# A change to a kernel

A Trainium2 kernel in raw Bass. Each change is traced through the code before it is run; then its result is given, and at the end why.

## The inputs

From the reference program:

~~~python
D_MODEL = 1024
BATCH = 1
SEQ = 512
DEPTH = 1
EPS = 1e-6
CONV_WIDTH = D_MODEL
CONV_K = 3
GDN_HEADS = 8
GDN_DK = 128
GDN_DV = 128
GDN_CONV_K = 4
GDN_CHUNK = 64
GDN_QK = GDN_HEADS * GDN_DK
GDN_VW = GDN_HEADS * GDN_DV
D_FF = 256 * ((8 * D_MODEL // 3 + 255) // 256)
FFN_CONV_K = 3
IN_SPLITS = (CONV_WIDTH, CONV_WIDTH, CONV_WIDTH, GDN_QK, GDN_QK, GDN_VW, GDN_VW, GDN_HEADS, GDN_HEADS, D_MODEL, D_MODEL)
IN_WIDTH = sum(IN_SPLITS)
CHUNK = 64
HEAD_DIM = 64
POOL_WINDOWS = (2, 4, 8, 16)
POOL_WIDTH = D_MODEL // 4
POOL_GROUP = POOL_WIDTH // len(POOL_WINDOWS)
DSA_WIDTH = 3 * D_MODEL // 8
DSA_HEADS = DSA_WIDTH // HEAD_DIM
FOX_WIDTH = 3 * D_MODEL // 8
FOX_HEADS = FOX_WIDTH // HEAD_DIM
MIX_WIDTH = POOL_WIDTH + DSA_WIDTH + FOX_WIDTH
IDX_HEADS = 8
IDX_DIM = 32
DSA_TOPK_MAX = 256
DSA_QBLOCK = 32
FOX_QBLOCK = 128
RMS_EPS = 1e-6
IN_COLS = 2 * POOL_WIDTH + 4 * DSA_WIDTH + IDX_HEADS * IDX_DIM + IDX_DIM + IDX_HEADS + 4 * FOX_WIDTH + FOX_HEADS
def setup_inputs(seed=0):
    out = dict(first_inputs(seed))
    for name, value in second_inputs(seed + 1).items():
        if name != "x":
            out[name + "_2"] = value
    return out
def setup_inputs(seed=0):
    import zlib
    import numpy as np
    out = dict(_drawn_inputs(seed))
    spreads = {}
    factors = {'gdn_norm_g': 7.622, 'norm_ffn_g': 3.721, 'norm_g_2': 5.373, 'final_g_2': 2.808}
    for name, (base, spread) in spreads.items():
        noise = np.random.default_rng([zlib.crc32(name.encode()), seed]).standard_normal(out[name].shape)
        drawn = base * np.exp(spread * noise) if base else spread * noise
        out[name] = __import__('jax').numpy.asarray(drawn.astype(out[name].dtype))
    for name, factor in factors.items():
        out[name] = (out[name] * factor).astype(out[name].dtype)
    return out
~~~

## The kernel

This version passes the check below. Parts that the changes do not touch are left out, as marked.

~~~python
from contextlib import ExitStack
import concourse.bass as bass
from concourse import mybir
P = 128
F32 = mybir.dt.float32
F32R = mybir.dt.float32r
ALU = mybir.AluOpType
ACT = mybir.ActivationFunctionType
AX_X = mybir.AxisListType.X
ds = bass.ds
T = 512
TC = T // P
D = 1024
KD = D // P
HEADS = 8
FF = 2816
FB = FF // P
# ... lines 18 to 23 left out
H_HI, H_LO = 0, KD
YA_HI, YA_LO = 2 * KD, 3 * KD
YB_HI, YB_LO = 4 * KD, 5 * KD
MIX_HI, MIX_LO = 2 * KD, 3 * KD
# ... lines 28 to 36 stand in the diff
R_MIX_G = 0
R_CONV_A = 8
R_CONV_G = 32
R_FFN_G = 128
R_CONV_F = 136
R_FIN_G = R_CONV_F + 3 * 2 * FB
R_G2 = R_FIN_G + 8
R_PSC = R_G2 + 8
R_GDN_G = R_PSC + 2
R_END = R_GDN_G + 1
PAR_DMAS = 13
HX = 6
GROUPS = HX
IDX_HEADS = 8
TOPK = 128
FILL, TAKEN = -3.0e38, -3.3e38
B_PV, B_PG, B_DQ, B_DK, B_DV, B_DG, B_IQ = 0, 256, 512, 896, 1280, 1664, 2048
B_IK, B_IW, B_FQ, B_FK, B_FV, B_FG, B_FF = 2304, 2336, 2344, 2728, 3112, 3496, 3880
# ... lines 55 to 62 stand in the diff
W_ORDER = (5, 6, 7, 2, 3, 4, 0, 1)
B = 32
# ... lines 65 to 103 stand in the diff
                todo.setdefault(start + 4 * c + 5 + t % 2, []).append((0, ("t", c, t)))
                todo.setdefault(start + 4 * c, []).append((3, ("s", c, t)))
# ... lines 106 to 112 stand in the diff
            todo.setdefault(first[b] + n, []).append((6, ("window", b)))
    for b in range(2):
        todo.setdefault(4 * last - 4 + b, []).append((4, ("pool", b)))
# ... lines 116 to 122 stand in the diff
    return 2 * TC * (t // 2) + 2 * c + t % 2
class Steps:
    def __init__(self, eng, sem):
        self.eng, self.sem, self.base, self.n = eng, sem, 0, 0
# ... lines 127 to 135 left out
def hybrid_block_kernel(nc, x, norm_mix_g, w_in, conv_a_w, gdn_conv_w, gdn_A_log, gdn_dt_bias, gdn_norm_g,
                        w_a_out, w_b_out, w_o, norm_ffn_g, w_up, ffn_conv_w, w_down, norm_final_g,
                        w_in_2, norm_g_2, pool_w_2, pool_scale_2, fox_bf_2, w_out_2, final_g_2, out):
    with ExitStack() as ctx:
        def sb(name, shape, dt=F32):
            return ctx.enter_context(nc.sbuf_tensor(name, shape, dt))
        def sem(name):
            return ctx.enter_context(nc.semaphore(name))
        S = sb("S", [P, P])
# ... lines 145 to 159 left out
        par = sb("par", [P, R_END])
# ... lines 161 to 175 left out
        act_a = sb("act_a", [P, SLOTS_A, T], F32R)
        xT = sb("xT", [P, KD, T])
        gate = sb("gate", [P, KD, T])
        qc = sb("qc", [P, T])
        kc = sb("kc", [P, T])
        vc = sb("vc", [P, T])
        cx = sb("cx", [P, T])
        ca = sb("ca", [P, T])
        zs = sb("zs", [P, T])
        Kt = sb("Kt", [P, TC, P])
        Vt = sb("Vt", [P, TC, P])
        KT = sb("KT", [P, TC, P])
        QT = sb("QT", [P, TC, P])
        dec = sb("dec", [P, TC, P])
        LT = sb("LT", [P, TC, P])
        AT = sb("AT", [P, TC, P])
# ... lines 192 to 194 left out
        ob = sb("ob", [P, TC, P])
# ... lines 196 to 202 left out
        vraw = sb("vraw", [P, T])
        pw = sb("pw", [P, 2, P])
        gfin = sb("gfin", [P, D])
        wk = sb("wk", [P, D])
# ... lines 207 to 215 left out
        def flat(t):
            return t[:].rearrange("p c j -> p (c j)")
        def ring(g, what):
            return gate[:, 4 * (g % 2) + what, :]
        vt = (Kt, Vt)
        iq = (flat(KT), flat(QT))
        ik4 = flat(dec)
        iwff = Ui
        relu = (flat(Yb), zs[:])
        prob = (qc[:], kc[:], flat(Yb), zs[:])
        sg = (vc, cx)
        ot = ca
        pTs = ([pT[:, j, :] for j in range(TC)], [flat(Ui), flat(Ti), ob[:].rearrange("p c j -> p (c j)"), pT_odd[:]])
        pvb = flat(KT)
        wins = ((flat(QT), flat(dec)), (flat(LT), flat(AT)))
        gb = ctx.enter_context(nc.psum_tensor("gb", [P, 4, T], F32))
        gd = ctx.enter_context(nc.psum_tensor("gd", [P, 4, T], F32))
# ... lines 233 to 240 stand in the diff
            return ap.unsqueeze(1).to_broadcast([P, TC, P])
        def row_at(m):
            at = TC * (m * (E - 1) - m * (m - 1) // 2)
            return flat(Ti)[:, at:at + TC * (E - 1 - m)].rearrange("p (c i) -> p c i", c=TC)
        def rows(b, n=1):
            return slice(b * B, b * B + n * B)
# ... lines 247 to 252 left out
        unit_done = sem("unit_done")
# ... lines 254 to 258 left out
        dve_order = sem("dve_order")
# ... lines 260 to 272 left out
        hn_hi = sem("hn_hi")
        h_ready = sem("h_ready")
# ... lines 275 to 341 left out
        mix_hi = sem("mix_hi")
        mix_lo = sem("mix_lo")
# ... lines 344 to 353 stand in the diff
        up_silu = sem("up_silu")
        up_ready = sem("up_ready")
        up_hi = sem("up_hi")
        up_lo = sem("up_lo")
        iw_extra = sem("iw_extra")
        late_landed = sem("late_landed")
# ... lines 360 to 366 stand in the diff
        f_ready = sem("f_ready")
        f_cum = sem("f_cum")
        f_tok = sem("f_tok")
        f_turned = sem("f_turned")
        f_rows = sem("f_rows")
# ... lines 372 to 376 left out
        v_turn_done = sem("v_turn_done")
        v_ready = sem("v_ready")
        s_done = sem("s_done")
# ... lines 380 to 385 left out
        ot_ready = sem("ot_ready")
        m_hi = sem("m_hi")
        m_lo = sem("m_lo")
        win_ready = sem("win_ready")
# ... lines 390 to 405 left out
        N_DN = [N_UP[0] + 2 * FF_CUT[0], 0]
        N_UP[1] = N_DN[0] + 2 * KD
# ... lines 408 to 414 stand in the diff
        R_UP = [R_D + KD, R_D + KD + FF_CUT[0] + KD]
        R_DN = [R_UP[0] + FF_CUT[0], R_UP[1] + FF_CUT[1]]
# ... lines 417 to 419 left out
        def _(sp):
            def load(n, i, src, k=KD):
                if not isinstance(n, int) or n >= 4:
                    sp.wait_ge(split_ready, n - 3)
                dst = raw[:, i % 4, 0:k * P].rearrange("p (k n) -> p k n", k=k)
                sp.dma_start(dst, src).then_inc(raw_landed[i % 4], 16)
# ... lines 426 to 443 left out
            for src, at, n in ((gdn_A_log, 0, 8), (gdn_dt_bias, 8, 8), (fox_bf_2, 16, 6)):
                sp.dma_start(rows8[:, at:at + n], src.to_broadcast([P, n])).then_inc(par_landed, 16)
# ... lines 446 to 483 left out
            for u, (what, g, c) in enumerate(Z_UNITS):
                n = N_Z + u
                if what == "thin":
                    sp.wait_ge(split_ready, n - 3)
                    dst = raw[:, n % 4, :].rearrange("p (k n) -> p k n", k=KD)
# ... lines 489 to 509 left out
        def _(pe):
            def unit(n, i, b, k0, rhs_hi, rhs_lo, kn=KD, first=True, last=True, parts=1, ready=None, high=None):
                pe.wait_ge(split_ready, n + 1)
                todo = []
                for k in range(kn):
                    hi = whi[:, i % 2, k * P:k * P + P]
                    lo = wlo[:, i % 2, k * P:k * P + P]
                    a, c = slot(rhs_hi + k0 + k), slot(rhs_lo + k0 + k)
                    todo += [(hi, a), (lo, a), (hi, c)]
                each = len(todo) // parts
                for m, (l, r) in enumerate(todo):
                    if high and m % 3 == 0:
                        pe.wait_ge(high[0], high[1] + m // 3 + 1)
                    if ready and m % 3 == (2 if high else 0):
                        pe.wait_ge(ready[0], ready[1] + m // 3 + 1)
                    ins = pe.matmul(gb[:, b, :], l, r, start=(first and m == 0), stop=(last and m == len(todo) - 1))
                    if m == len(todo) - 1:
                        ins.then_inc(unit_done, 1)
                    if (m + 1) % each == 0:
                        yield
# ... lines 530 to 680 left out
            def head(h, peeled):
                for s in range(8):
                    if peeled and s == 0:
                        continue
                    if s >= 4:
                        free, count = ((conv_done, 3 * h + 1), (conv_done, 3 * h + 2), (conv_done, 3 * h + 3),
# ... lines 687 to 739 left out
            def down(f, i):
                kh = FF_CUT[f] // 2
                for q in range(2):
                    pe.wait_ge(out_read, 2 * i + (R_DN[f] + q - 1))
                    for s in range(2):
                        if s == 0:
                            pe.wait_ge(up_lo, f * FF_CUT[0] + kh)
                        whole(N_DN[f] + 4 * i + 2 * q + s, N_DN[f] + 2 * q + s, q,
                              s * kh, FF_HI, FF_LO, kn=kh, first=(s == 0), last=(s == 1),
                              ready=(up_lo, f * FF_CUT[0] + kh) if q == 0 and s == 1 else None)
            def ups(f, i, opening):
                for q in range(2):
                    for s in range(2):
# ... lines 753 to 759 left out
                        u = unit(N_UP[f] + 4 * i + 2 * q + s, N_UP[f] + 2 * q + s, 2 * q + s, 0, H_HI, H_LO, parts=4,
                                 ready=(h_ready, KD) if first else None, high=(hn_hi, KD) if first else None)
                        for m in range(4):
                            next(u)
                            if first and m == 1:
# ... lines 765 to 767 left out
                                norm_sum(ca[:], False, True).then_inc(xsq_used, 1)
# ... lines 769 to 779 left out
            def third_sums():
                pe.wait_ge(sq_added, 3 * (KD - 2))
                norm_sum(zs[:], True, False)
                norm_sum(flat(Kt), True, False, 2)
                pe.wait_ge(xsq_ready, 4 * KD - 1)
                norm_sum(ca[:], False, True).then_inc(xsq_used, 1)
                pe.wait_ge(xsq_ready, 4 * KD)
                norm_sum(flat(QT), False, True, 2).then_inc(xsq_used, 1)
            def beside(e):
                what = e[0]
# ... lines 790 to 796 stand in the diff
                elif what == "cum_f":
                    pe.wait_ge(f_ready, 1)
                    pe.matmul(gd[:, 3, 0:HX * TC], triu[:], sm[:, 0, 0:HX * TC], start=True, stop=False)
                    pe.matmul(gd[:, 3, 0:HX * TC], ones[:], sm[:, 1, 0:HX * TC], start=False, stop=True).then_inc(f_cum, 1)
                elif what == "turn_f":
                    pe.wait_ge(f_tok, 1)
                    for c in range(TC):
                        ins = pe.transpose(gd[0:HX, 2, c * P:c * P + P], sm[:, 2, c * HX:c * HX + HX], ident[:])
# ... lines 805 to 816 stand in the diff
                              start=True, stop=True).then_inc(score_done, 1)
                elif what == "turn_v":
                    g = e[1]
                    pe.wait_ge(z_read, V_READ[g])
                    if g == 0:
                        pe.wait_ge(f_rows, 1)
                        pe.wait_ge(pT_ready, 2)
                    else:
                        pe.wait_ge(pT_ready, TC * 2 * g + (TC if g == GROUPS - 1 else 2))
                    for c in range(TC):
                        ins = pe.transpose(gd[:, 2, c * P:c * P + P], vraw[:, c * P:c * P + P], ident[:])
                    ins.then_inc(v_turn_done, 1)
                elif what == "s":
# ... lines 830 to 837 stand in the diff
                            pe.wait_ge(relu_ready, (TC - 1) * IDX_HEADS - 1 + t)
                    n = pair_step(c, t)
                    if n >= 2:
                        pe.wait_ge(exp_ready, n - 1)
                    q = ring(g, i if g < 3 else 0)
                    r = slice(0, P) if g < 3 else slice(64 * i, 64 * i + 64)
                    pe.matmul(gd[:, i, 0:(c + 1) * P], q[r, c * P:c * P + P], ring(g, 2 + i)[r, 0:(c + 1) * P],
                              start=True, stop=True).then_inc(s_done, 1)
                elif what == "t":
                    _, c, t = e
                    n = pair_step(c, t)
                    pe.wait_ge(p_ready, n + 1)
                    if n == 0:
                        pe.wait_ge(f_rows, 1)
                    if n >= 1:
                        pe.wait_ge(pT_ready, n)
                    pe.wait_ge(v_ready, t // 2 + (0 if c < (2 if t >= 2 * GROUPS - 2 else 1) else 1))
# ... lines 855 to 857 left out
                elif what == "pv":
# ... lines 859 to 861 left out
                    if g:
                        pe.wait_ge(ot_ready, g)
                    for j in range(TC):
                        for i in range(2):
                            ins = pe.matmul(gd[64 * i:64 * i + 64, 3, j * P:T], vt[g % 2][:, j, 64 * i:64 * i + 64],
                                            pTs[i][j][:, j * P:T], start=(j == 0), stop=(j == TC - 1))
                            if j == TC - 1:
                                ins.then_inc(pv_done, 1)
                elif what == "pool":
# ... lines 871 to 887 stand in the diff
                        third_sums()
                    for e in plan.get((u, m), ()):
                        beside(e)
                for _ in p:
                    pass
            for e in plan[(len(Z_UNITS), 0)]:
# ... lines 894 to 898 left out
            for c in (2, 3, 1, 0):
                pe.wait_ge(*((ot_ready, GROUPS + 2), (ot_ready, GROUPS + 2), (exp_ready, TC * 2 * GROUPS),
                             (ot_ready, GROUPS))[c])
                for half in range(2):
                    for j in range(4):
                        pe.matmul(place(c, half)[:, j * P:j * P + P], xT[:, 4 * half + j, c * P:c * P + P], ident[:],
                                  start=(j == 0), stop=False, skip_group_check=True)
            for i, k in enumerate(W_ORDER):
                n = N_W + i
# ... lines 908 to 915 stand in the diff
                        for m, (l, r) in enumerate(((hi, wh), (lo, wh), (hi, wl))):
                            ins = pe.matmul(place(c, half), l, r, start=False, stop=(i == KD - 1 and m == 2),
# ... lines 918 to 920 left out
                    elif c == TC - 1:
                        ins.then_inc(unit_done, 1)
        @block.scalar
        def _(sc):
            def split(n, i, k=KD):
                sc.wait_ge(raw_landed[i % 4], (n + 4 - i % 4) * 4)
                if not isinstance(n, int) or n >= 2:
                    sc.wait_ge(unit_done, n - 1)
                sc.activation(whi[:, i % 2, 0:k * P], raw[:, i % 4, 0:k * P], ACT.Copy).then_inc(hi_ready, 1)
            def norm_square(dst, src, gain=1.0):
                sc.activation(dst, src, ACT.Square, scale=gain).then_inc(xsq_ready, 1)
            def norm_split(done):
                for k in range(KD):
                    sc.wait_ge(hn_ready, KD * done + k + 1)
                    sc.activation(act_a[:, H_HI + k, :], (qc, kc, vc)[k % 3][:], ACT.Copy).then_inc(hn_hi, 1)
            for k in range(KD):
                sc.wait_ge(x_turned, k + 1)
                sc.activation(xT[:, k, :], gd[:, 2 + k % 2, :], ACT.Copy).then_inc(xT_ready, 1)
# ... lines 939 to 945 left out
            sc.wait_ge(unit_done, 1)
            sc.activation(flat(ob), gb[:, 3, :], ACT.Copy).then_inc(ab_ready, 1)
# ... lines 948 to 957 left out
            def step(g, h):
# ... lines 959 to 989 left out
                elif 19 <= g <= 29:
# ... lines 991 to 995 left out
                    elif what == 1:
                        sc.wait_ge(vn_done, 4 * h + c + 1)
                        if c < TC - 1:
                            sc.activation(vd[:], gd[:, 3, 0:P], ACT.Copy,
                                          scale=rr[:, R_BKD, c:c + 1]).then_inc(vd_ready, 1)
# ... lines 1001 to 1008 left out
            def first_half(h, s):
                sc.wait_ge(unit_done, N_B + 8 * h + s + 1)
                if s < 3:
                    if s == 0:
                        sc.wait_ge(taps_ready, h + 1)
                    sc.activation((qc, kc, vc)[s][:], gb[:, s, :], ACT.Copy,
                                  scale=hw[:, 4 * s + 3:4 * s + 4]).then_inc(tap_first, 1)
# ... lines 1016 to 1026 left out
            def second_half(h, s):
                if s < 3:
# ... lines 1029 to 1032 left out
                    dst = (flat(QT), flat(KT), vc[:])[s]
# ... lines 1034 to 1081 left out
            with sc.Fori(0, KD // 2) as i:
                for q in range(2):
# ... lines 1084 to 1087 left out
                    sc.activation(act_a[:, ds(2 * i + (MIX_HI + q), 1), :].rearrange("p a t -> p (a t)"), (qc, kc)[q][:],
                                  ACT.Copy, scale=0.5).then_inc(mix_hi, 1)
                    split(N_C2 + 4 * i + 2 * q + 3, N_C2 + 2 * q + 3)
            for j in range(KD):
# ... lines 1092 to 1094 left out
                sc.activation(act_a[:, H_HI + j, :], xT[:, j, :], ACT.Copy,
                              scale=par[:, R_FFN_G + j:R_FFN_G + j + 1]).then_inc(hn_hi, 1)
# ... lines 1097 to 1101 left out
            sc.activation(flat(Vt), gd[:, 1, :], ACT.Copy).then_inc(xrf_kept, 1)
            for f in range(2):
                with sc.Fori(0, FF_CUT[f] // 2) as i:
                    for q in range(2):
                        for s in range(2):
# ... lines 1107 to 1109 left out
                            dst = ((qc, kc), (vc, cx))[q][s]
                            sc.activation(dst[:], scaled[s], ACT.Copy,
                                          scale=par[:, ds(2 * i + (R_CONV_F + 2 * 2 * FB + s * FB + f * FF_CUT[0] + q), 1)]
                                          ).then_inc(up_first, 1)
                            if s == 0:
                                sc.wait_ge(up_conv, j + 1)
                                sc.activation(dst[:], dst[:], ACT.Silu).then_inc(up_silu, 1)
                            else:
                                sc.wait_ge(up_ready, j + 1)
                                sc.activation(act_a[:, ds(2 * i + (FF_HI + q), 1), :].rearrange("p a t -> p (a t)"),
                                              (qc, vc)[q][:], ACT.Copy).then_inc(up_hi, 1)
# ... lines 1121 to 1124 left out
                else:
                    for j in range(KD):
# ... lines 1127 to 1129 left out
                        sc.activation(act_a[:, H_HI + j, :], xT[:, j, :], ACT.Copy,
                                      scale=par[:, R_G2 + j:R_G2 + j + 1]).then_inc(hn_hi, 1)
                        if j >= 3:
                            sc.wait_ge(sq_added, KD - 2 + 2 * (j - 2))
                        norm_square((cx, ca)[j % 2][:] if j else zs[:], xT[:, j, :])
                        norm_square(flat((KT, QT)[j % 2]) if j else flat(Kt), xT[:, j, :],
                                    par[:, R_FIN_G + j:R_FIN_G + j + 1])
# ... lines 1137 to 1193 stand in the diff
                elif what == "turn_f":
                    sc.wait_ge(f_turned, 1)
                    sc.activation(frow[:, 0, :], gd[0:HX, 2, :], ACT.Copy)
                    sc.activation(frow[:, 1, :], gd[0:HX, 2, :], ACT.Copy, scale=-1.0).then_inc(f_rows, 1)
                elif what == "score":
                    _, n, c, h = e
# ... lines 1200 to 1203 left out
                elif what == "turn_v":
                    g = e[1]
                    sc.wait_ge(v_turn_done, g + 1)
                    if g >= 2:
                        sc.wait_ge(pv_done, 2 * (g - 1))
                    sc.activation(flat(vt[g % 2]), gd[:, 2, :], ACT.Copy).then_inc(v_ready, 1)
                elif what == "s":
                    _, c, t = e
# ... lines 1212 to 1221 left out
                elif what == "t":
                    _, c, t = e
# ... lines 1224 to 1227 left out
                    if t % 2 == 0:
                        sc.activation(pT[:, 0:c + 1, c * P:c * P + P],
                                      gd[:, 2, 0:(c + 1) * P].rearrange("p (j q) -> p j q", q=P), ACT.Copy).then_inc(pT_ready, 1)
# ... lines 1231 to 1252 left out
            for c in range(TC):
# ... lines 1254 to 1256 left out
                src = gb[:, 2 * c:2 * c + 2, :] if c < 2 else gd[:, 2 * c - 4:2 * c - 2, :]
# ... lines 1258 to 1260 left out
        def _(dve):
# ... lines 1262 to 1574 left out
            for f in range(2):
                with dve.Fori(0, FF_CUT[f] // 2) as i:
                    own.enter(i, 4)
                    for q in range(2):
                        for s in range(2):
                            j = 2 * i + (f * FF_CUT[0] + q)
                            dst = ((qc, kc), (vc, cx))[q][s]
                            dve.wait_ge(unit_done, N_UP[f] + 4 * i + 2 * q + s + 1)
                            dve.tensor_tensor(scaled[s], gb[:, 2 * q + s, :], flat(Vt), ALU.mult).then_inc(up_scaled, 1)
# ... lines 1584 to 1593 left out
                            if s == 1:
# ... lines 1595 to 1597 left out
                                dve.tensor_tensor(g[:], g[:], dst[:], ALU.mult).then_inc(up_ready, 1)
                                dve.wait_ge(up_hi, j + 1)
                                dve.tensor_tensor(act_b[:, ds(2 * i + (FF_LO - SLOTS_A + q), 1), :].rearrange("p a t -> p (a t)"), g[:],
                                                  act_a[:, ds(2 * i + (FF_HI + q), 1), :].rearrange("p a t -> p (a t)").bitcast(F32),
                                                  ALU.subtract).then_inc(up_lo, 1)
                own.leave(FF_CUT[f] // 2)
                def down(i, q, last=False):
                    split(N_DN[f] + 4 * i + 2 * q + 2, N_DN[f] + 2 * q + 2)
                    dve.wait_ge(unit_done, N_DN[f] + 4 * i + 2 * q + 2)
                    xj = xT[:, ds(2 * i + q, 1), :].rearrange("p a t -> p (a t)")
                    dve.tensor_tensor(xj, xj, gb[:, q, :], ALU.add).then_inc(out_read, 1)
# ... lines 1609 to 1614 left out
                else:
                    for j in range(KD):
                        down(j // 2, j % 2, last=j == KD - 1)
                        dve.wait_ge(hn_hi, 2 * KD + j + 1)
                        dve.scalar_tensor_tensor(act_a[:, H_LO + j, :], xT[:, j, :], par[:, R_G2 + j:R_G2 + j + 1],
                                                 act_a[:, H_HI + j, :].bitcast(F32),
                                                 ALU.mult, ALU.subtract).then_inc(h_ready, 1)
# ... lines 1622 to 1624 left out
            split(N_Z + 1, N_Z + 1)
            dve.wait_ge(xsq_used, KD + 3)
            sum_positions(2, Kt)
# ... lines 1628 to 1641 stand in the diff
                    dve.tensor_scalar(col(8, IDX_HEADS), t[:, :, B_IW - B_IK:B_IW - B_IK + IDX_HEADS], float(IDX_HEADS) ** -0.5, None, ALU.mult)
                    link(dve.tensor_tensor(col(4, HX), t[:, :, P - HX:P],
# ... lines 1644 to 1647 left out
                elif what == "log_f":
# ... lines 1649 to 1664 left out
                elif what == "score":
                    _, n, c, h = e
# ... lines 1667 to 1679 left out
                elif what == "round":
                    _, r, c = e
# ... lines 1682 to 1686 left out
                elif what == "s":
                    _, c, t = e
# ... lines 1689 to 1697 left out
                    dve.wait_ge(s_done, n + 1)
                    dve.tensor_tensor_reduce(gd[:, t % 2, 0:w], gd[:, t % 2, 0:w], bias, -1.0, -MASKED, ALU.add,
                                             ALU.min, small[:, 8 + k:9 + k]).then_inc(max_ready, 1)
                elif what == "weigh":
                    _, c, t = e
# ... lines 1703 to 1708 left out
                elif what == "window":
                    next(pool_windows[e[1]])
# ... lines 1711 to 1717 stand in the diff
                elif what == "low":
# ... lines 1719 to 1746 stand in the diff
                for dst in wins[g] * (1 + g):
                    link(dve.tensor_copy(dst[:, 0:have], src[:, 0:have]))
                    link(dve.tensor_tensor(dst[:, have:T], src[:, have:T], src[:, 0:T - have], ALU.add))
                    src, have = dst, 2 * have
                    yield
                res = wins[g][0]
                for rows, win in zip((slice(0, 64), slice(64, P)), wins[g]):
# ... lines 1754 to 1756 left out
                    ins = dve.tensor_tensor(res[rows, 0:16], res[rows, 0:16], pvb[rows, 0:16], ALU.subtract)
                    if rows.start == 0:
                        link(ins)
                        yield
                ins.then_inc(win_ready, 1)
                yield
# ... lines 1763 to 1769 stand in the diff
                low(GROUPS + b, b)
            for u in range(len(Z_UNITS)):
# ... lines 1772 to 1781 stand in the diff
                pool_out(b)
            for i in range(1, KD):
                split(N_W + i, N_W + i)
            dve.wait_ge(late_landed, 16 * 5)
            for c in range(TC):
                dve.wait_ge(orr, c + 1)
                src = gb[:, 2 * c:2 * c + 2, :] if c < 2 else gd[:, 2 * c - 4:2 * c - 2, :]
# ... lines 1789 to 1791 left out
        def _(pool):
# ... lines 1793 to 1805 left out
            pool.memset(flat(Y3), 0.0).then_inc(zeros_ready, 1)
# ... lines 1807 to 1812 left out
            def model_norm(norm):
                pool.wait_ge(xss_ready, norm + 1)
                pool.tensor_tensor(rr[:, 4, :], rr[:, 0, :], mhalf[:], ALU.pow).then_inc(xr_ready, 1)
            model_norm(0)
            def head_a(h):
# ... lines 1818 to 1822 left out
                for m in range(E - 1):
# ... lines 1824 to 1828 left out
                    pool.tensor_tensor(Ue[:, :, m + 1:E], Ue[:, :, m + 1:E], elt[:, :, 0:n],
                                       ALU.subtract).then_inc(el_done, 1)
# ... lines 1831 to 1846 left out
            for j in range(1, KD - 1):
# ... lines 1848 to 1850 left out
                pool.tensor_tensor(zs[:], zs[:], (cx, ca)[j % 2][:], ALU.add).then_inc(sq_added, 1)
# ... lines 1852 to 1861 left out
            for g in range(2):
                for i in range(2):
                    rows = slice(64 * i, 64 * i + 64)
# ... lines 1865 to 1880 left out
            keep(cbias[:, T - P:T], cbias[:, T - P:T], [[-1, P]], 0, 1, fill=NEG)
            link(pool.memset(selb[:, 0:P], 0.0))
            pool.memset(selb[0:64, 64:P], NEG).then_inc(pads_ready, 1)
            def decay_rows(g):
                for i in range(2):
                    r = 64 - 64 * i
# ... lines 1887 to 1904 stand in the diff
                pool.tensor_tensor(wlo[:, n % 2, :], raw[:, n % 4, :], whi[:, n % 2, :].bitcast(F32),
                                   ALU.subtract).then_inc(split_ready, 1)
                k = n - (N_Z + 13)
                if 0 <= k < KD:
                    link(pool.tensor_scalar(xT[:, k, :], xT[:, k, :], par[:, R_FIN_G + k:R_FIN_G + k + 1], None, ALU.mult))
                    pool.tensor_tensor(xT[:, k, :], xT[:, k, :], final_row, ALU.mult).then_inc(xT_norm, 1)
# ... lines 1911 to 1917 left out
def kernel(**inputs):
# ... lines 1919 to 1924 left out
    for name in _INS:
        a = _np.ascontiguousarray(inputs[name])
        arrays[f"in_{name}_dram"] = a
        args.append(nc.dram_tensor(f"in_{name}_dram", a.shape, _mybir.dt.from_np(a.dtype), kind="ExternalInput").ap())
    args.append(nc.dram_tensor("out_0_dram", (1, T, D), F32, kind="ExternalOutput").ap())
# ... lines 1930 to 1932 left out
~~~

## The check

Each version is built for the chip and then run in the instruction-level simulator with its race detector on. The run must end, and the outputs must be finite and agree with the reference within bounds. A version can fail by a data race, a semaphore race, a deadlock, NaN or inf, wrong values, a read of memory that it has not written, or a refusal by the build. The simulator fills memory that was never written with NaN and refuses most reads of bytes that still belong to an earlier tile.

## Change 1, to the kernel above

~~~diff
--- before.py
+++ after.py
@@ -28,9 +28,6 @@
 FF_CUT = (12, 10)
 FF_HI, FF_LO = 2 * KD, 4 * KD
 SLOTS_A = 4 * KD
-Z_HI, Z_LO = 2 * KD, 3 * KD
-OUT_HI, OUT_LO = 0, KD
-RAW_UNITS = 4
 C_G, C_NEGE, C_E, C_BETA, C_BKD, C_EL = (TC * i for i in range(6))
 N_COL = 6 * TC
 N_TAP = 3 * 4 + 3
@@ -55,8 +52,7 @@
 B_END = B_FF + HX
 SEL_AT = [P * c * (c + 1) // 2 for c in range(TC + 1)]
 Z_UNITS = ([("thin", 0, 0), ("iq", 0, B_IQ), ("iq", 1, B_IQ + P)]
-           + [(w, 0, c) for w, c in (("k", B_FK), ("q", B_FQ), ("v", B_FV), ("g", B_FG))]
-           + [(w, g, c + g * P) for g in range(1, 3) for w, c in (("q", B_FQ), ("k", B_FK), ("v", B_FV), ("g", B_FG))]
+           + [(w, g, c + g * P) for g in range(3) for w, c in (("k", B_FK), ("q", B_FQ), ("v", B_FV), ("g", B_FG))]
            + [(w, g + 3, c + g * P) for g in range(2) for w, c in (("q", B_DQ), ("k", B_DK), ("v", B_DV), ("g", B_DG))]
            + [("q", 5, B_DQ + 2 * P), ("k", 5, B_DK + 2 * P)] + [("pv", b, B_PV + b * P) for b in range(2)]
            + [("v", 5, B_DV + 2 * P), ("g", 5, B_DG + 2 * P)] + [("pg", b, B_PG + b * P) for b in range(2)])
@@ -65,39 +61,28 @@
 E = 16
 R_B2, R_KLEN, R_BKD = 3, 2, 7
 MASKED = -3.0e38
-def readers():
-    n = {"act": 0, "dve": 0}
-    out = []
-    for what, _, _ in Z_UNITS:
-        who = "dve" if what in ("k", "iq", "thin") else "act"
-        n[who] += 1
-        out.append((who, n[who]))
-    return out
-Z_READER = readers()
 def reads_of(what):
-    return [count for (name, _, _), (_, count) in zip(Z_UNITS, Z_READER) if name == what]
-Q_READ, K_READ, V_READ, G_READ, PV_READ, PG_READ = (reads_of(w) for w in ("q", "k", "v", "g", "pv", "pg"))
+    return [u + 1 for u, (name, _, _) in enumerate(Z_UNITS) if name == what]
+Q_READ, K_READ, V_READ, PV_READ = (reads_of(w) for w in ("q", "k", "v", "pv"))
 def schedule():
     at = {}
     put = lambda u, m, e: at.setdefault((u, m), []).append(e)
     put(1, 2, ("spread", 2))
-    put(1, 2, ("norm", 0))
-    put(2, 0, ("turn_iw",))
-    put(2, 1, ("spread", 3))
-    put(2, 2, ("norm", 1))
-    put(3, 1, ("log_f",))
-    put(4, 2, ("cum_f",))
-    put(5, 0, ("turn_f",))
+    put(2, 1, ("turn_iw",))
+    put(2, 2, ("spread", 3))
+    put(3, 0, ("log_f",))
+    put(4, 1, ("cum_f",))
+    put(4, 3, ("turn_f",))
     todo = [(c, h) for c in range(1, TC) for h in range(IDX_HEADS)]
     for n, (c, h) in enumerate(todo):
-        put((14 + n * 10 // 24) // 4, (14 + n * 10 // 24) % 4, ("score", n, c, h))
+        put((14 + n * 13 // 24) // 4, (14 + n * 13 // 24) % 4, ("score", n, c, h))
     rounds = [(r, c) for c in range(1, TC) for r in range(TOPK // 8)]
     for n, (r, c) in enumerate(rounds):
         put((20 + n * 62 // 47) // 4, (20 + n * 62 // 47) % 4, ("round", r, c))
     todo = {}
     last = len(Z_UNITS)
     for g in range(GROUPS):
-        start = 4 * 6 + 16 * g
+        start = 4 * 7 + 15 * g
         for c in range(TC):
             for t in (2 * g, 2 * g + 1):
                 todo.setdefault(start + 4 * c + 3 + t % 2, []).append((5, ("weigh", c, t)))
@@ -106,7 +91,7 @@
         todo.setdefault(start + 20, []).append((1, ("pv", g)))
         todo.setdefault(min(start + 21, 4 * last), []).append((2, ("mix", g)))
         todo.setdefault(min(start + 22, 4 * last), []).append((3, ("low", g)))
-        todo.setdefault(start + (7 if g < GROUPS - 1 else 10), []).append((2, ("turn_v", g)))
+        todo.setdefault(start + (7 if g < GROUPS - 1 else 11), []).append((2, ("turn_v", g)))
     first = [4 * Z_UNITS.index(("pv", b, B_PV + b * P)) + 5 for b in range(2)]
     for b, steps in enumerate((4, 6)):
         for n in range(steps):
@@ -116,7 +101,7 @@
     for slot in sorted(todo):
         for _, e in sorted(todo[slot], key=lambda x: x[0]):
             put(slot // 4, slot % 4, e)
-    assert max(todo) == 4 * last
+    assert max(todo) <= 4 * last
     return at
 TO_2K = 72
 def pair_step(c, t):
@@ -233,8 +218,7 @@
         xin = gate[:].rearrange("p (c a) t -> p c (a t)", c=TC)
         prow = Kt[:].rearrange("p c j -> p (c j)")
         scaled = (flat(ob), flat(Yb))
-        token_row, final_row = flat(ob), wk[:, 0:T]
-        fresh = (qc[:], kc[:], vc[:], cx[:], ca[:], flat(LT), flat(AT), flat(Kt))
+        token_row, final_row = wk[:, 0:T], wk[:, T:2 * T]
         def wide(ap):
             return ap.unsqueeze(2).to_broadcast([P, TC, P])
         def over(ap):
@@ -344,10 +328,8 @@
         xT_norm = sem("xT_norm")
         xrf_kept = sem("xrf_kept")
         xrc_kept = sem("xrc_kept")
-        zn_ready = sem("zn_ready")
-        z_hi = sem("z_hi")
-        z_lo = sem("z_lo")
         ik_ready = sem("ik_ready")
+        gate_silu = sem("gate_silu")
         up_scaled = sem("up_scaled")
         up_first = sem("up_first")
         up_conv = sem("up_conv")
@@ -360,7 +342,6 @@
         late_clear = sem("late_clear")
         pads_ready = sem("pads_ready")
         z_read = sem("z_read")
-        z_read_v = sem("z_read_v")
         iw_turned = sem("iw_turned")
         iw_split = sem("iw_split")
         f_exp = sem("f_exp")
@@ -408,7 +389,7 @@
         N_DN[1] = N_UP[1] + 2 * FF_CUT[1]
         N_Z = N_DN[1] + 2 * KD
         N_W = N_Z + len(Z_UNITS)
-        POOL_SPLITS = range(N_Z + 5, N_W)
+        POOL_SPLITS = range(N_Z + 9, N_W)
         plan = schedule()
         R_C2 = KD
         R_D = R_C2 + KD
@@ -790,7 +771,7 @@
                 if what == "spread":
                     norm_spread(e[1], *((5, 3) if e[1] == 2 else ()))
                 elif what == "turn_iw":
-                    pe.wait_ge(z_read_v, 1)
+                    pe.wait_ge(z_read, 1)
                     for c in range(TC):
                         ins = pe.transpose(gd[:, 2, c * P:c * P + P], flat(iwff)[:, c * P:c * P + P], ident[:])
                     ins.then_inc(iw_turned, 1)
@@ -805,12 +786,11 @@
                     ins.then_inc(f_turned, 1)
                 elif what == "score":
                     _, n, c, h = e
-                    pe.wait_ge(z_read_v, 3)
+                    pe.wait_ge(z_read, 3)
                     pe.wait_ge(ik_ready, 1)
                     if n >= 2:
                         pe.wait_ge(relu_ready, n - 1)
                     else:
-                        pe.wait_ge(xrc_kept, 1)
                         pe.wait_ge(xrb_kept, 1)
                     r = slice(32 * (h % 4), 32 * (h % 4) + 32)
                     pe.matmul(gd[:, n % 2, 0:(c + 1) * P], iq[h // 4][r, c * P:c * P + P], ik4[r, 0:(c + 1) * P],
@@ -830,8 +810,7 @@
                     _, c, t = e
                     g, i = t // 2, t % 2
                     if c == 0:
-                        pe.wait_ge(z_read, Q_READ[g])
-                        pe.wait_ge(z_read_v, K_READ[g])
+                        pe.wait_ge(z_read, max(Q_READ[g], K_READ[g]))
                         if g < 3:
                             pe.wait_ge(f_put[g], 64)
                         if t < 2:
@@ -871,17 +850,15 @@
                     b = e[1]
                     pe.wait_ge(win_ready, b + 1)
                     pe.wait_ge(late_landed, 16 * 5)
-                    pe.wait_ge(z_read, (V_READ, G_READ)[b][GROUPS - 1])
+                    pe.wait_ge(z_read, len(Z_UNITS) - 3 + b)
                     pe.matmul(gb[:, (len(Z_UNITS) - 4 + b) % 4, :], pw[:, b, :], wins[b][0], start=True, stop=True).then_inc(pool_done, 1)
             for u in range(len(Z_UNITS)):
                 if u >= 4:
-                    reader, count = Z_READER[u - 4]
-                    pe.wait_ge({"act": z_read, "dve": z_read_v}[reader], count)
-                if u == 1:
+                    pe.wait_ge(z_read, u - 3)
+                if u == 4:
                     pe.wait_ge(pads_ready, 1)
-                p = unit(N_Z + u, N_Z + u, u % 4, 0, H_HI if u < RAW_UNITS else Z_HI, H_LO if u < RAW_UNITS else Z_LO,
-                         parts=4, ready=(h_ready, 2 * KD) if u == 0 else (z_lo, 0) if u == RAW_UNITS else None,
-                         high=(hn_hi, 2 * KD) if u == 0 else (z_hi, 0) if u == RAW_UNITS else None)
+                p = unit(N_Z + u, N_Z + u, u % 4, 0, H_HI, H_LO, parts=4,
+                         ready=(h_ready, 2 * KD) if u == 0 else None, high=(hn_hi, 2 * KD) if u == 0 else None)
                 for m in range(4):
                     next(p)
                     if (u, m) == (0, 1):
@@ -908,8 +885,8 @@
                 pe.wait_ge(split_ready, n + 1)
                 pe.wait_ge(m_lo, i + 1)
                 for c in range(TC):
-                    hi = act_a[:, OUT_HI + k, c * P:c * P + P]
-                    lo = act_a[:, OUT_LO + k, c * P:c * P + P]
+                    hi = act_a[:, MIX_HI + k, c * P:c * P + P]
+                    lo = act_a[:, MIX_LO + k, c * P:c * P + P]
                     for half in range(2):
                         wh = whi[:, n % 2, half * T:half * T + T]
                         wl = wlo[:, n % 2, half * T:half * T + T]
@@ -1137,57 +1114,26 @@
                     split(N_DN[1] + 2 * KD + 1, N_DN[1] + 2 * KD + 1)
             def z_out(u):
                 what, g, _ = Z_UNITS[u]
-                src = gb[:, u % 4, :]
-                if what not in ("k", "iq", "thin"):
-                    sc.wait_ge(unit_done, N_Z + u + 1)
-                if what == "q" and g < 3:
-                    if g == 2:
-                        sc.wait_ge(s_done, TC * 2)
-                    for i in range(2):
-                        r = slice(64 * i, 64 * i + 64)
-                        ins = sc.activation(ring(g, i)[r, :], src[r, :], ACT.Copy, scale=0.125)
-                    ins.then_inc(z_read, 1)
-                elif what == "q":
-                    sc.wait_ge(s_done, TC * 2 * (g - 1))
-                    sc.activation(ring(g, 0), src, ACT.Copy, scale=0.125).then_inc(z_read, 1)
-                elif what == "v":
-                    if g:
-                        sc.wait_ge(v_turn_done, g)
-                    sc.activation(vraw[:], src, ACT.Copy).then_inc(z_read, 1)
-                elif what == "g":
-                    if g >= 2:
-                        sc.wait_ge(ot_ready, g - 1)
-                    sc.activation(sg[g % 2][:], src, ACT.Silu).then_inc(z_read, 1)
-                elif what == "pv":
-                    if g:
-                        sc.wait_ge(win_ready, 1)
-                    sc.activation(pvb, src, ACT.Copy).then_inc(z_read, 1)
-                elif what == "pg":
-                    if g == 0:
-                        sc.wait_ge(ot_ready, GROUPS - 1)
-                    else:
-                        sc.wait_ge(ot_ready, GROUPS)
-                    sc.activation(sg[g][:], src, ACT.Silu).then_inc(z_read, 1)
+                if what in ("g", "pg"):
+                    sc.wait_ge(z_read, u + 1)
+                    sc.activation(sg[g % 2][:], sg[g % 2][:], ACT.Silu).then_inc(gate_silu, 1)
             def mixed(i, k):
                 sc.wait_ge(ot_ready, i + 1)
-                sc.activation(act_a[:, OUT_HI + k, :], ot[:], ACT.Copy).then_inc(m_hi, 1)
+                sc.activation(act_a[:, MIX_HI + k, :], ot[:], ACT.Copy).then_inc(m_hi, 1)
             def beside(e):
                 what = e[0]
                 if what == "spread":
                     if e[1] == 2:
                         sc.wait_ge(xrb_ready, 3)
                         sc.activation(token_row, gd[:, 3, :], ACT.Copy).then_inc(xrc_kept, 1)
-                        sc.wait_ge(z_read_v, 1)
-                        for i in range(4):
-                            ins = sc.activation(ik4[32 * i:32 * i + 32, :], flat(iwff)[0:32, :], ACT.Copy)
-                        ins.then_inc(ik_ready, 1)
                     else:
                         sc.wait_ge(xrb_ready, 4)
                         sc.activation(final_row, gd[:, 1, :], ACT.Copy).then_inc(xrb_kept, 1)
-                elif what == "norm":
-                    for k in range(4 * e[1], 4 * e[1] + 4):
-                        sc.wait_ge(zn_ready, k + 1)
-                        sc.activation(act_a[:, Z_HI + k, :], fresh[k], ACT.Copy).then_inc(z_hi, 1)
+                elif what == "turn_iw":
+                    sc.wait_ge(z_read, 1)
+                    for i in range(4):
+                        ins = sc.activation(ik4[32 * i:32 * i + 32, :], flat(iwff)[0:32, :], ACT.Copy)
+                    ins.then_inc(ik_ready, 1)
                 elif what == "log_f":
                     sc.wait_ge(iw_split, 1)
                     sc.activation(sm[:, 3, 0:HX * TC], sm[:, 2, 0:HX * TC], ACT.Exp, scale=-1.0).then_inc(f_exp, 1)
@@ -1628,14 +1574,7 @@
             dve.scalar_tensor_tensor(rr[:, 1, :], rr[:, 0, :], EPS * D, ss[:, 1, :], ALU.mult, ALU.add).then_inc(xss_ready, 1)
             def beside(e):
                 what = e[0]
-                if what == "norm":
-                    dve.wait_ge(xrc_kept, 1)
-                    if e[1] == 1:
-                        z_out(1)
-                    for k in range(4 * e[1], 4 * e[1] + 4):
-                        dve.scalar_tensor_tensor(fresh[k], xT[:, k, :], par[:, R_G2 + k:R_G2 + k + 1], token_row,
-                                                 ALU.mult, ALU.mult).then_inc(zn_ready, 1)
-                elif what == "turn_iw":
+                if what == "turn_iw":
                     dve.wait_ge(iw_turned, 1)
                     t = bank(gd[:, 2, :])
                     col = lambda i, k: sm[:, i, 0:TC * k].rearrange("p (c h) -> p c h", h=k)
@@ -1711,7 +1650,7 @@
                 elif what == "pv":
                     g = e[1]
                     dve.wait_ge(pv_done, 2 * g + 2)
-                    dve.wait_ge(z_read, G_READ[g])
+                    dve.wait_ge(gate_silu, g + 1)
                     if g:
                         dve.wait_ge(m_lo, g)
                     dve.tensor_tensor(ot[:], gd[:, 3, :], sg[g % 2][:], ALU.mult).then_inc(ot_ready, 1)
@@ -1719,28 +1658,45 @@
                     low(e[1], (5, 6, 7, 2, 3, 4)[e[1]])
             def low(i, k):
                 dve.wait_ge(m_hi, i + 1)
-                dve.tensor_tensor(act_a[:, OUT_LO + k, :], ot[:], act_a[:, OUT_HI + k, :].bitcast(F32),
+                dve.tensor_tensor(act_a[:, MIX_LO + k, :], ot[:], act_a[:, MIX_HI + k, :].bitcast(F32),
                                   ALU.subtract).then_inc(m_lo, 1)
             def z_out(u):
                 what, g, _ = Z_UNITS[u]
-                if what in ("k", "iq", "thin"):
-                    dve.wait_ge(unit_done, N_Z + u + 1)
+                src = gb[:, u % 4, :]
+                dve.wait_ge(unit_done, N_Z + u + 1)
                 if u == 0:
                     dve.wait_ge(xrc_kept, 1)
+                if u == 3:
+                    dve.wait_ge(pads_ready, 1)
+                def scale(dst, rows=slice(0, P), factor=1.0):
+                    return dve.scalar_tensor_tensor(dst[rows, :], src[rows, :], factor, token_row[rows, :], ALU.mult, ALU.mult)
+                halves = (slice(0, 64), slice(64, P))
                 if what == "thin":
-                    dve.tensor_tensor(flat(iwff), gb[:, u % 4, :], token_row, ALU.mult).then_inc(z_read_v, 1)
+                    ins = scale(flat(iwff))
                 elif what == "iq":
-                    dve.tensor_tensor(iq[g], gb[:, u % 4, :], token_row, ALU.mult).then_inc(z_read_v, 1)
+                    ins = scale(iq[g])
                 elif what == "k":
                     if g >= 2:
                         dve.wait_ge(s_done, TC * 2 * (g - 1))
-                    for i in range(2):
-                        r = slice(64 * i, 64 * i + 64)
-                        if u < RAW_UNITS:
-                            ins = dve.tensor_tensor(ring(g, 2 + i)[r, :], gb[r, u % 4, :], token_row[r, :], ALU.mult)
-                        else:
-                            ins = dve.tensor_copy(ring(g, 2 + i)[r, :], gb[r, u % 4, :])
-                    ins.then_inc(z_read_v, 1)
+                    for i, r in enumerate(halves):
+                        ins = scale(ring(g, 2 + i), r)
+                elif what == "q" and g < 3:
+                    if g == 2:
+                        dve.wait_ge(s_done, TC * 2)
+                    for i, r in enumerate(halves):
+                        ins = scale(ring(g, i), r, 0.125)
+                elif what == "q":
+                    dve.wait_ge(s_done, TC * 2 * (g - 1))
+                    ins = scale(ring(g, 0), factor=0.125)
+                elif what == "v":
+                    if g:
+                        dve.wait_ge(v_turn_done, g)
+                    ins = scale(vraw)
+                elif what in ("g", "pg"):
+                    ins = scale(sg[g % 2])
+                elif what == "pv":
+                    ins = scale(pvb)
+                ins.then_inc(z_read, 1)
             def windows(g):
                 dve.wait_ge(z_read, PV_READ[g])
                 src, have = pvb, 1
@@ -1763,7 +1719,7 @@
             pool_windows = [windows(g) for g in range(2)]
             def pool_out(b):
                 dve.wait_ge(pool_done, b + 1)
-                dve.wait_ge(z_read, PG_READ[b])
+                dve.wait_ge(gate_silu, GROUPS + b + 1)
                 dve.wait_ge(m_lo, GROUPS + b)
                 dve.scalar_tensor_tensor(ot[:], gb[:, (len(Z_UNITS) - 4 + b) % 4, :], par[:, R_PSC + b:R_PSC + b + 1], sg[b][:],
                                          ALU.mult, ALU.mult).then_inc(ot_ready, 1)
@@ -1772,10 +1728,11 @@
                 if u:
                     split(N_Z + u + 1, N_Z + u + 1)
                 for m in range(4):
-                    if m == 1 and u and u != 2:
+                    if m == 1 and u:
                         z_out(u - 1)
                     for e in plan.get((u, m), ()):
                         beside(e)
+            z_out(len(Z_UNITS) - 1)
             for e in plan[(len(Z_UNITS), 0)]:
                 beside(e)
             for b in range(2):
@@ -1887,18 +1844,13 @@
                     h = 2 * g + i
                     pool.dma_start(ring(g, i)[r + 32:r + 33, :], frow[h:h + 1, 0, :]).then_inc(f_put[g], 16)
                     pool.dma_start(ring(g, 2 + i)[r:r + 1, :], frow[h:h + 1, 1, :]).then_inc(f_put[g], 16)
-            for k in range(KD):
-                pool.wait_ge(z_hi, k + 1)
-                pool.tensor_tensor(act_a[:, Z_LO + k, :], fresh[k], act_a[:, Z_HI + k, :].bitcast(F32),
-                                   ALU.subtract).then_inc(z_lo, 1)
+            pool.wait_ge(f_rows, 1)
+            decay_rows(0)
+            decay_rows(1)
             pool.wait_ge(xrb_kept, 1)
             pool.wait_ge(split_ready, POOL_SPLITS[0])
             for n in POOL_SPLITS:
-                if n == N_Z + 7:
-                    pool.wait_ge(f_rows, 1)
-                    decay_rows(0)
-                    decay_rows(1)
-                if n == N_Z + 12:
+                if n == N_Z + 13:
                     pool.wait_ge(s_done, TC * 2)
                     decay_rows(2)
                 pool.wait_ge(hi_ready, n + 1)
~~~

### Trace

1. Hunks in order.
- Constants: Z_HI/Z_LO, OUT_*, RAW_UNITS go.
- Z_UNITS: groups 0-2 all become k, q, v, g. Still 31 units: 0 thin, 1-2 iq, k/q/v/g at 3-6, 7-10, 11-14; q/k/v/g at 15-18, 19-22; q5 23, k5 24, pv 25-26, v5 27, g5 28, pg 29-30.
- `reads_of` returns `u + 1`; one count, z_read.
- schedule: norm gone, small events move, start = 28+15g, scores spread by 13/24, last turn_v +11.
- assert becomes `<=`.
- token_row/final_row become the halves of wk; fresh gone.
- Semaphores: zn_ready, z_hi, z_lo, z_read_v out; gate_silu in.
- POOL_SPLITS from N_Z+9.
- PE: waits on z_read, all units on H slots, pool wait, W operands from MIX slots.
- ACT: z_out only applies Silu; the ik4 copy moves to turn_iw.
- DVE: z_out evacuates every unit, multiplied by token_row; pv and pool_out wait on gate_silu.
- Pool: z_lo loop gone, decay_rows(0), (1) before the split loop, (2) at N_Z+13.

2. Values. Can all units use H? H holds x times g2; the old Z slots held that times token_row. Column scaling of the right operand commutes with the matmul, so `scale` after it gives the same product; q has factor 0.125, and the gate is scaled before Silu. Equal numbers.

3. One increment per unit? Every branch of the new z_out sets ins, then `ins.then_inc(z_read, 1)`. Trips: u=1..30 call z_out(0..29) at m=1, and z_out(30) follows the loop: 31. The old skip at u=2 went with norm. PE's `pe.wait_ge(z_read, u - 3)`: unit 4 into bank 0 needs 1 (z_out(0), slot 5); unit 30 into bank 2 needs 27, z_out(26), slot 109. The banks match.

4. Readiness by slot; z_out(u) runs at slot 4u+5.
- s starts at 28+15g: 28, 43, 58, 73, 88, 103. The later of q and k lands at 21, 37, 53, 69, 85, 101.
- turn_v at 35, 50, 65, 80, 95, 114; v lands at 25, 41, 57, 73, 89, 113.
- pv at 48, 63, 78, 93, 108, 123; g lands at 29, 45, 61, 77, 93, 117. On DVE z_out precedes beside in a slot.
- The latest slot is 124, so the assert holds.

5. Start-up cycle? DVE z_out(0) at (1,1) waits xrc_kept; ACT raises it at (1,2) after PE's spread at (1,2). PE reaches that with splits N_Z and N_Z+1, done before the DVE loop. PE turn_iw at (2,1) needs z_read 1. ACT turn_iw fills ik4 at (2,1). log_f at (3,0) follows iw_split. Score 0 is at slot 14, (3,2), and needs z_read 3: z_out(2) at (3,1), requiring only unit 2. cum_f is at slot 17, turn_f at 19. No cycle among printed waits. ACT's loop, which sets where its z_out stands, is left out.

6. Score's wait on xrc_kept was removed. Is gd bank 3 still protected from cum_f while ACT reads it? PE's earlier z_read 1 comes from z_out(0), which waited xrc_kept. Bank 1 keeps its xrb_kept wait. Protected through that chain.

7. Score and round timing: last score 14+23*13//24 = 26, before s at 28 reuses banks 0 and 1. Chunk 1's eighth score is at slot 17, its rounds start at 20; the last round is at 80, while group 3 reaches c=3 at 85. In order.

8. Ring pads: which wait covers DVE's first ring write? z_out(3) has `dve.wait_ge(pads_ready, 1)`. The decay DMA writes padded rows too: PE waits pads_ready before unit 4, turn_f follows at (4,3), f_rows follows that, and Pool waits f_rows. DMA rows 96 and 64 (i=0), 32 and 0 (i=1) avoid the halves q and k write. decay_rows(2) waits s_done 8. Unit 13, slot 52, can proceed since s of group 0 ends at 40, and f_put[2] is needed at 58.

9. Ring reuse: k of g=2 waits s_done 8; q of 3, 4, 5 wait 16, 24, 32 at slots 65, 81, 97, while s ends at 55, 70, 85. Each producer precedes.

10. Splits: does the DVE-to-Pool handover keep the count? Pool waits split_ready N_Z+9, which DVE's split of N_Z+8 gives. DVE's split body is left out, but it was already called with Pool's indices, so it depends on POOL_SPLITS. xT scaling still covers N_Z+13 to N_Z+20.

11. sg is vc/cx. ACT rewrites in place after z_read; counts run g0..g5 = 1..6, pg = 7, 8, as `GROUPS + b + 1` expects. The ACT wait on ot_ready was removed: can z_out overwrite a gate still being read? The reader is DVE's own pv: g=2 writes at 61 after pv(0) at 48; pg0 at 121 after pv(4) at 108; z_out(30) after pv(5) at 123, on the same queue. For g=2, 3 and 4 the low step's m_hi wait also proves the reader finished. For pg1 only queue order separates read and write.

12. pvb likewise: window 0 takes slots 105-108, z_out(26) overwrites at 109, and the win_ready wait is gone. The last subtract of window 0 reads pvb without link. Is this write-after-read a hazard? The VectorE page of the Trainium skill calls the queue strict FIFO, and its measured unsafe case is read-after-write with no semaphore; here the later instruction only overwrites what the earlier one consumed. Its overlap warning concerns one instruction's operands. This closes by that strict order, with some doubt about the detector.

13. pool matmuls: bank (27+b)%4 = 3, 0, last held by units 27 and 28; waits 28 and 29 match z_out(27) and z_out(28). W's gb writes wait ot_ready 8, after pg1.

14. act_a: MIX_HI is slots 16-23, MIX_LO 24-31, inside 32. PE's down reads of those finished before the Z units. H, slots 0-15, is read until unit 30 and no longer overwritten. `low`, `mixed` and W name the same slots.

15. wk is [128,1024], exactly two T rows. token_row must live until z_out(30), final_row until N_Z+20. Earlier final_row sat at columns 0:T for the same span. Users of wk in left-out lines cannot be judged. ob, once token_row, is free for pTs before it is needed.

16. Operands: `scale` has one PSUM input, an SBUF row on the same partitions, and fp32 output; the float factor is legal as an immediate. Halves start at 0 and 64 in all operands. All dst values are tensors or APs that take `[rows, :]`.

17. Weighing: no printed line gives a missing producer, wrong count or cycle. The riskiest new access is DVE overwriting pvb and cx right after its own reads, closed by VectorE's strict FIFO; behind it stand the hidden users of wk's second half. The forecast is a pass.

Verdict before the run: it passes the check (chance of passing: 79 in 100).

### Result

The version failed with a data race.

~~~text
RaceCondition: Single-core race (core 0)
WRITE(KT) without proper synchronization with prior op READ(KT) which is DVE instruction #1480, but this WRITE is only synchronized with DVE instructions through #1479.
Prior Instruction I-7608 : DVE TensorTensor wait:S[dve_order]>=372 out=[dt.float32@QT_set+32768:[[512, 64], [1, 16]]] in=[dt.float32@QT_set+32768:[[512, 64], [1, 16]], dt.float32@KT_set+32768:[[512, 64], [1, 16]]] op=AluOpType.subtract  update:S[win_ready]++1
Current Instruction I-7610 : DVE TensorScalarPtr wait:S[unit_done]>=200 out=[dt.float32@KT_set:[[512, 128], [1, 512]]] in=[dt.float32@gb_set+1024:[[2048, 128], [1, 512]], 1, dt.float32@wk_set:[[1024, 128], [1, 512]]] op0=AluOpType.mult reverse0=False op1=AluOpType.mult reverse1=False apply_transpose=False is_tensor_scalar_addr=False is_scalar_tensor_tensor=True is_tensor_tensor_scan=False negate_second_output=False  update:S[z_read]++1
~~~

## Trying a fix

The message sets DVE's write of KT, carrying `update:S[z_read]++1` (I-7610), against DVE's earlier read of KT (I-7608), the last subtract of window 0, which raises win_ready. The write is ordered only through instruction #1479; the read is #1480. `pvb` is `flat(KT)`, and slot 109 runs z_out(26) after window 0 ended at 108. The change moved this copy from ACT to DVE and dropped `sc.wait_ge(win_ready, 1)`. Step 12 let queue order stand for that wait; the check does not. A repair can wait for win_ready 1 before the second copy. The gate branch lost its ot_ready waits likewise: z_out(30) rewrites cx after pv(5), before low(5) waits m_hi. Restoring the old counts in the new writer supplies both without moving work back to ACT.

~~~diff
--- before.py
+++ after.py
@@ -1694,6 +1694,11 @@
                     ins = scale(vraw)
                 elif what in ("g", "pg"):
+                    prior = g - 1 if what == "g" else GROUPS - 1 + g
+                    if prior > 0:
+                        dve.wait_ge(ot_ready, prior)
                     ins = scale(sg[g % 2])
                 elif what == "pv":
+                    if g:
+                        dve.wait_ge(win_ready, 1)
                     ins = scale(pvb)
                 ins.then_inc(z_read, 1)
~~~

The win_ready wait covers the subtract itself. The gate waits ask for ot_ready 1, 2, 3, 4 in groups 2 to 5, then 5 and 6 for the pool gates; pv(5) at slot 123 precedes z_out(30), so each count is raised earlier on the same queue and no cycle arises. The remaining risk is what the stop hid: the end of ACT's left-out loop, and left-out users of wk while token_row is still live. A pass is likelier. Chance of passing: 77 in 100.

The patched version passed the check.

The run confirms that the patched version meets every part of the check; it was not run on a chip. The patch cures the fault by completion waits and keeps evacuation on DVE. The gate hunk was not tested alone: its last wait, for pg1, supplies missing order, while for groups 2 to 5 and pg0 earlier low steps already supply it.

## Why change 1 failed

The race detector wants a semaphore wait or an explicit drain that covers the last read, even between two VectorE instructions. ACT's wait on window 0 protected pvb before; ACT's ot_ready waits did so for the gates. The same rule applies to pg1, likely also a race.

On a chip, the VectorE page's held model has the rewrite of pvb start only when earlier Vector instructions have finished, since its output starts in quadrant 0 and the last subtract's in quadrant 2. By that model only the checker objects to that pair; not run.

The trace in hindsight. Step 12 reached the exact pair and closed it: "This closes by that strict order, with some doubt about the detector". It took FIFO issue for completion order, and took a page's measured read-after-write case as leave for a write-after-read. It also credits the VectorE page with the strict FIFO statement, which stands on the PSUM and TensorE pages. The printed code links dependent DVE ops, a sign that queue order alone was not relied on.

Step 11 saw the second pair, "For pg1 only queue order separates read and write", and left it without a finding. The patched version orders it by waiting for ot_ready 6. Step 17 repeats the mistake for both buffers: it calls the overwriting of pvb and cx "closed by VectorE's strict FIFO" and forecasts a pass.

Step 7 miscounts: the last round is at 20 + 47*62//47 = 82, not 80. It is still before 85.

To carry over. When a buffer's writer moves to the engine that also reads it and the cross-engine wait is dropped, find a semaphore wait that covers the last read; this checker does not accept DVE queue order for a write after a read.
